# A change to a kernel

A Trainium2 kernel in Tile. Each change is traced through the code before it is run; then its result is given, and at the end why.

## The reference

~~~python
import math
import jax, jax.numpy as jnp
from jax import lax
import numpy as np
D_MODEL = 1024
BATCH = 1
SEQ = 512
DEPTH = 1
D_CONV = 1024
CONV_K = 31
D_RNN = 1280
LRU_HEADS = 16
LRU_BLOCK = D_RNN // LRU_HEADS
LRU_CONV_K = 4
LRU_C = 8.0
D_FF = ((int(math.ceil(8 * D_MODEL / 3)) + 255) // 256) * 256
IN_SPLITS = (2 * D_CONV, D_RNN, D_RNN, D_MODEL, D_MODEL)
D_IN = sum(IN_SPLITS)
EPS = 1e-6
kernel_name = "hybrid_conformer_conv_rglru_gated_block"
def rmsnorm(x, g):
    xf = x.astype(jnp.float32)
    y = xf * lax.rsqrt(jnp.mean(xf * xf, axis=-1, keepdims=True) + EPS)
    return (y * g.astype(jnp.float32)).astype(x.dtype)
def layernorm(x, g, b):
    xf = x.astype(jnp.float32)
    mu = jnp.mean(xf, axis=-1, keepdims=True)
    xc = xf - mu
    var = jnp.mean(xc * xc, axis=-1, keepdims=True)
    y = xc * lax.rsqrt(var + EPS) * g.astype(jnp.float32) + b.astype(jnp.float32)
    return y.astype(x.dtype)
def causal_depthwise_conv(u, w, b):
    k, c = w.shape
    u_pad = jnp.pad(u, ((0, 0), (k - 1, 0), (0, 0)))
    y = lax.conv_general_dilated(
        u_pad, w[:, None, :].astype(u.dtype), window_strides=(1,), padding='VALID',
        dimension_numbers=('NWC', 'WIO', 'NWC'), feature_group_count=c)
    return y + b.astype(u.dtype)
def _linear_recurrence_combine(left, right):
    a1, b1 = left
    a2, b2 = right
    return a1 * a2, a2 * b1 + b2
def rg_lru(xb, wa, ba, wx, bx, lam):
    bsz, s, d = xb.shape
    xf = xb.astype(jnp.float32)
    xh = xf.reshape(bsz, s, LRU_HEADS, LRU_BLOCK)
    r = jax.nn.sigmoid(jnp.einsum('bshi,hij->bshj', xh, wa.astype(jnp.float32)).reshape(bsz, s, d)
                       + ba.astype(jnp.float32))
    i = jax.nn.sigmoid(jnp.einsum('bshi,hij->bshj', xh, wx.astype(jnp.float32)).reshape(bsz, s, d)
                       + bx.astype(jnp.float32))
    log_a = -LRU_C * r * jax.nn.softplus(-lam.astype(jnp.float32))
    a = jnp.exp(log_a)
    mult = jnp.sqrt(-jnp.expm1(2.0 * log_a))
    bterm = mult * (i * xf)
    _, h = lax.associative_scan(_linear_recurrence_combine, (a, bterm), axis=1)
    return h.astype(xb.dtype)
def setup_inputs(seed: int = 0) -> dict:
    key = jax.random.key(seed)
    ks = jax.random.split(key, 32)
    f32 = jnp.float32
    L = DEPTH
    def nrm(k, shape, fan_in, scale=1.0):
        return jax.random.normal(k, shape, f32) * (scale * fan_in ** -0.5)
    def small(k, shape, s=0.02):
        return jax.random.normal(k, shape, f32) * s
    x = jax.random.normal(ks[0], (BATCH, SEQ, D_MODEL), f32)
    a0 = jax.random.uniform(ks[16], (L, D_RNN), f32, 0.9, 0.999)
    lru_lambda = jnp.log(a0) - jnp.log1p(-a0)
    return {
        "x": x,
        "norm1_g": 1.0 + small(ks[1], (L, D_MODEL)),
        "w_in": nrm(ks[2], (L, D_MODEL, D_IN), D_MODEL),
        "b_in": small(ks[3], (L, D_IN)),
        "conv_dw_w": nrm(ks[4], (L, CONV_K, D_CONV), CONV_K),
        "conv_dw_b": small(ks[5], (L, D_CONV)),
        "conv_ln_g": 1.0 + small(ks[6], (L, D_CONV)),
        "conv_ln_b": small(ks[7], (L, D_CONV)),
        "conv_w_out": nrm(ks[8], (L, D_CONV, D_MODEL), D_CONV),
        "conv_b_out": small(ks[9], (L, D_MODEL)),
        "lru_conv_w": nrm(ks[10], (L, LRU_CONV_K, D_RNN), LRU_CONV_K),
        "lru_conv_b": small(ks[11], (L, D_RNN)),
        "lru_wa": nrm(ks[12], (L, LRU_HEADS, LRU_BLOCK, LRU_BLOCK), LRU_BLOCK),
        "lru_ba": small(ks[13], (L, D_RNN)),
        "lru_wx": nrm(ks[14], (L, LRU_HEADS, LRU_BLOCK, LRU_BLOCK), LRU_BLOCK),
        "lru_bx": small(ks[15], (L, D_RNN)),
        "lru_lambda": lru_lambda,
        "lru_w_out": nrm(ks[17], (L, D_RNN, D_MODEL), D_RNN),
        "w_mix_out": nrm(ks[18], (L, D_MODEL, D_MODEL), D_MODEL),
        "norm2_g": 1.0 + small(ks[19], (L, D_MODEL)),
        "ffn_w1": nrm(ks[20], (L, D_MODEL, D_FF), D_MODEL),
        "ffn_w3": nrm(ks[21], (L, D_MODEL, D_FF), D_MODEL),
        "ffn_w2": nrm(ks[22], (L, D_FF, D_MODEL), D_FF),
        "norm_f_g": 1.0 + small(ks[23], (D_MODEL,)),
    }
def reference(x, norm1_g, w_in, b_in, conv_dw_w, conv_dw_b, conv_ln_g, conv_ln_b,
              conv_w_out, conv_b_out, lru_conv_w, lru_conv_b, lru_wa, lru_ba, lru_wx,
              lru_bx, lru_lambda, lru_w_out, w_mix_out, norm2_g, ffn_w1, ffn_w3, ffn_w2,
              norm_f_g):
    split_idx = list(np.cumsum(IN_SPLITS)[:-1])
    for l in range(DEPTH):
        h = rmsnorm(x, norm1_g[l])
        z = h @ w_in[l] + b_in[l]
        z_glu, z_rx, z_rg, z_ga, z_gb = jnp.split(z, split_idx, axis=-1)
        u = z_glu[..., :D_CONV] * jax.nn.sigmoid(z_glu[..., D_CONV:])
        u = causal_depthwise_conv(u, conv_dw_w[l], conv_dw_b[l])
        u = jax.nn.silu(layernorm(u, conv_ln_g[l], conv_ln_b[l]))
        y_a = u @ conv_w_out[l] + conv_b_out[l]
        xb = causal_depthwise_conv(z_rx, lru_conv_w[l], lru_conv_b[l])
        hb = rg_lru(xb, lru_wa[l], lru_ba[l], lru_wx[l], lru_bx[l], lru_lambda[l])
        y_b = (hb * jax.nn.gelu(z_rg, approximate=True)) @ lru_w_out[l]
        m = jax.nn.sigmoid(z_ga) * y_a + jax.nn.sigmoid(z_gb) * y_b
        x = x + m @ w_mix_out[l]
        h = rmsnorm(x, norm2_g[l])
        x = x + (jax.nn.silu(h @ ffn_w1[l]) * (h @ ffn_w3[l])) @ ffn_w2[l]
    return rmsnorm(x, norm_f_g)
_drawn_inputs = setup_inputs
def setup_inputs(seed=0):
    import zlib
    import numpy as np
    out = dict(_drawn_inputs(seed))
    spreads = {}
    factors = {'norm1_g': 5.179,
     'b_in': 2.971,
     'conv_dw_b': 16.362,
     'conv_ln_g': 40.078,
     'conv_ln_b': 42.212,
     'conv_b_out': 30.379,
     'lru_conv_b': 11.073,
     'lru_ba': 41.321,
     'lru_bx': 35.742,
     'norm2_g': 16.303,
     'norm_f_g': 24.489}
    for name, (base, spread) in spreads.items():
        noise = np.random.default_rng([zlib.crc32(name.encode()), seed]).standard_normal(out[name].shape)
        drawn = base * np.exp(spread * noise) if base else spread * noise
        out[name] = __import__('jax').numpy.asarray(drawn.astype(out[name].dtype))
    for name, factor in factors.items():
        out[name] = (out[name] * factor).astype(out[name].dtype)
    return out
~~~

## The kernel

This version passes the check below. Parts that the changes do not touch are left out, as marked.

~~~python
from contextlib import ExitStack, nullcontext
import concourse.bass as bass
import concourse.tile as tile
from concourse import mybir
from concourse.masks import make_identity
from concourse._compat import with_exitstack
F32 = mybir.dt.float32
F32R = mybir.dt.float32r
AF = mybir.ActivationFunctionType
ALU = mybir.AluOpType
P = 128
T = 512
D = 1024
DC = 1024
DR = 1280
DF = 2816
KC = 31
KL = 4
EPS = 1e-6
LRU_C = 8.0
NH, HB = 16, 80
NT = T // P
ND = D // P
NR = DR // P
NF = DF // P
SLOTS, SHORT = 61, 5
RAW = 4
HL = 5
AHEAD = 4
WARM, WARM_LATER = 13, 5
PACK = HB // 2
ROWS_G = HB + PACK
MEAN_LAG, LAG = 9, 7
LANE_IN, LANE_OUT, XB_LAG, STEP_ROOM, LOAD_AHEAD, GATE_LAG = 3, 0, 1, 8.3, 2, 2
WIDE = 3
SEVEN = (1, 2, 3, 4, 5, 6, 7, 8, 9, 10)
BEGUN, BEGUN_LATER = (1, 2), (3,)
SUMS_AT, SUMS_EVERY, OUT_SUMS_EVERY = 3, 1, 2
MIX_LATE_LAG, LATE_LAG = 2, 8
KEPT = {2: 1, 3: 2, 4: 3, 5: 4, 6: 5, 7: 6, 8: 7, 9: 7, 10: 7}
ROWS = [
    ("norm1_g", 8), ("b_in", 52), ("conv_dw_b", 8), ("conv_ln_g", 8), ("conv_ln_b", 8),
    ("conv_b_out", 8), ("lru_conv_b", 10),
    ("lru_lambda", 10), ("norm2_g", 8), ("lru_conv_w", 40),
    ("conv_dw_w", 248),
]
def head_rows(h):
    c0, c1, out = HB * h, HB * h + HB, []
    while c0 < c1:
        n = min(c1, P * (c0 // P + 1)) - c0
        out.append((c0 // P, c0 % P, c0 - HB * h, n))
        c0 += n
    return out
@with_exitstack
def tile_block(ctx, tc, a, out):
    nc = tc.nc
    pool = lambda name, bufs, **k: ctx.enter_context(tc.tile_pool(name=name, bufs=bufs, **k))
# ... lines 58 to 63 left out
    def tiles(tag, bufs):
        p_ = pool(tag, bufs)
        return lambda name, dtype=F32: p_.tile([P, T], dtype, tag=tag, name=name)
    longt, shortt = tiles("long", SLOTS), tiles("short", SHORT)
    def pairt(name, dtype=F32R):
        return longt(f"{name}h", dtype), longt(f"{name}l", dtype)
    def bank(name):
        return psum.tile([P, T], F32, tag="mm", name=name)
    def bank2(name):
        return psum2.tile([P, T], F32, tag="cv", name=name)
    vec, act, pe, pool_e = nc.vector, nc.scalar, nc.tensor, nc.gpsimd
    add = lambda o, x, y: vec.tensor_tensor(out=o, in0=x, in1=y, op=ALU.add)
    newest = {}
    put_off = []
    def sub(eng, o, x, y):
        return eng.tensor_tensor(out=o, in0=x, in1=y, op=ALU.subtract)
    def split_to(h, l, full, eng, copy=act.copy):
        copy(h, full)
        if eng is None:
            put_off.append((l, full, h.bitcast(F32)))
            return h, l
        last = sub(eng, l, full, h.bitcast(F32))
        newest["sub" if eng is pool_e else "low"] = last.ins
        return h, l
    def first_parts(h, l, full):
        for cs in (slice(0, T), slice(T, 2 * T)):
            (pool_e.tensor_copy if cs.start else act.copy)(h[:, cs], full[:, cs])
            newest["sub"] = sub(pool_e, l[:, cs], full[:, cs], h[:, cs].bitcast(F32)).ins
        return h, l
    def copy_halves(h, full):
        act.copy(h[:, :T], full[:, :T])
        act.copy(h[:, T:], full[:, T:])
    def lows_put_off(behind):
        while put_off:
            with tc.issue_after(behind):
                sub(vec, *put_off.pop(0))
    def split(name, full, eng, p_=None, copy=act.copy):
        p_ = p_ or pairt(name)
        return split_to(*p_, full, eng, copy)
# ... lines 103 to 105 left out
    loaded_raw = {}
    def wchunk(key, src, kt, cols, where="hl", lo=pool_e, after=None):
        chunks.append((key, src, kt, cols, where, lo, after))
    def load_chunk(i):
        key, src, kt, cols = chunks[i][:4]
        raw = raws.tile([P, 1024], F32, tag="raw", name=f"raw_{key}")
        if i == 0:
            for k in range(0, kt, 4):
                nc.sync.dma_start(raw[:, k * cols : (k + 4) * cols].rearrange("p (k n) -> p k n", k=4), src[:, k : k + 4, :])
        elif callable(src):
            src(raw)
        else:
            newest["load"] = newest["any"] = nc.sync.dma_start(raw[:, : kt * cols].rearrange("p (k n) -> p k n", k=kt), src).ins
        loaded_raw[i] = raw
    def emit_chunk():
        key, src, kt, cols, where, lo, after = chunks[emitted[0]]
# ... lines 122 to 127 left out
        if where == "gate":
            hl = hls.tile([P, 2, 1024], F32R, tag="hl", name=f"hl_{key}")
# ... lines 130 to 132 left out
        elif where == "hl":
            hl = hls.tile([P, 2, 1024], F32R, tag="hl", name=f"hl_{key}")
            if emitted[0] == 1:
                h, l = first_parts(hl[:, 0, :n], hl[:, 1, :n], rv)
            else:
                h, l = split_to(hl[:, 0, :n], hl[:, 1, :n], rv, lo, act.copy if emitted[0] > 2 else copy_halves)
            held[key] = (h.rearrange("p (k n) -> p k n", k=kt), l.rearrange("p (k n) -> p k n", k=kt))
        else:
            held[key] = [
                split_to(longt(f"{key}h{i}", F32R), longt(f"{key}l{i}", F32R), rv[:, i * T : (i + 1) * T], lo)
                for i in range(2)
            ]
    def emit_to(n):
        while emitted[0] < min(len(chunks), n):
            emit_chunk()
    def weights(key, ahead=AHEAD):
        i = next(i for i, c in enumerate(chunks) if c[0] == key)
        emit_to(i + 1 + ahead)
        newest["at"] = i
        return held.pop(key)
    w_in = a["w_in"][0].rearrange("(k p) n -> p k n", p=P)
    def w_in_chunk(m):
        wchunk(f"in{m}", w_in[:, :, m * P : (m + 1) * P], ND, P, lo=vec if len(chunks) == 1 else pool_e)
    GLU, RX, RG, GA, GB = 0, 16, 26, 36, 44
    gate_view = lambda v: v.rearrange("p (g e m n) -> p g e m n", g=2, e=2, m=2)
    def gate_chunk(q):
        def load(raw):
            v = gate_view(raw[:, :640])
            for g, name in enumerate(("lru_wa", "lru_wx")):
                w = a[name][0, 2 * q : 2 * q + 2]
                nc.sync.dma_start(v[PACK:ROWS_G, g, :, 0, :], w.rearrange("h r c -> r h c"))
                nc.sync.dma_start(v[:PACK, g].rearrange("p e m n -> p (e m) n"), w.rearrange("h (m r) c -> r (h m) c", m=2))
        def below(rv, h):
            x, y_ = (gate_view(v)[:ROWS_G] for v in (rv, h))
            act.copy(y_[:, :, :, 0, :], x[:, :, :, 0, :])
            sub(pool_e, y_[:, :, :, 1, :], x[:, :, :, 0, :], y_[:, :, :, 0, :].bitcast(F32))
            newest["sub"] = pool_e.tensor_copy(y_[:PACK, :, :, 1, :], x[:PACK, :, :, 1, :]).ins
        wchunk(f"gate{q}", load, 1, 640, where="gate", after=below)
    ORDER = """u0 u1 rx0 rx1 gb0 rx2 u2 gb1 h0 rx3 h1 h2 u3 rx4 h3 u4 h4 gb2 h5 rx5 h6 rg0 rx6 h7 u5 rx7 h8 gb3 rg1 rg2 rx8 h9 h10 rg3 gb4 u6 h11 rx9 h12 u7 h13 gb5 rg4 rg5 rg6 ga0 gb6 h14 ga1 gb7 ga2 rg7 h15 ga3 rg8 ga4 ga5 rg9 ga6 ga7""".split()
    ORDER = [(t.rstrip("0123456789"), int(t.lstrip("abcdefghijklmnopqrstuvwxyz"))) for t in ORDER]
    for kind, j in ORDER:
        if kind == "h":
            if j % 2 == 0:
                gate_chunk(j // 2)
        elif kind == "u":
            w_in_chunk(GLU + j)
            w_in_chunk(GLU + 8 + j)
        elif kind not in ("r", "g"):
            w_in_chunk({"rx": RX, "rg": RG, "gb": GB, "ga": GA}[kind] + j)
    lru_out = a["lru_w_out"][0].rearrange("(k p) n -> p k n", p=P)
    for j in range(8):
        for hf in range(2):
            wchunk(f"lo{j}_{hf}", lru_out[:, 5 * hf : 5 * hf + 5, j * P : (j + 1) * P], 5, P, lo=vec)
    conv_out = a["conv_w_out"][0].rearrange("(k p) n -> p k n", p=P)
    for j in [0, 4, 1, 5, 2, 6, 3, 7]:
        wchunk(f"co{j}", conv_out[:, :, j * P : (j + 1) * P], ND, P, lo=vec)
    dram = ctx.enter_context(tc.tile_pool(name="dram", bufs=1, space=bass.MemoryType.DRAM))
    IN_PLACE = ("t2", "t1", "t4", "t3")
    class Quartered:
        def __init__(self, name, w, kh, lo, parts=(), on_pool=(), put_off=()):
            self.name, self.w, self.kh = name, w, kh
            self.tile = lambda k, i: k + kh * i
            self.parts = {n: [None] * kh for n in parts}
            self.all_sums = {n: dram.tile([P, kh, T], F32, tag=f"{name}{n}", name=f"{name}{n}") for n in IN_PLACE if n not in parts}
            self.sums = {(n, k): v[:, k, :] for n, v in self.all_sums.items() for k in range(kh)}
            self.at = {}
            def quarter(n, k):
                if n[0] == "t":
                    return self.sums[n, k]
                i, h = int(n[1]) - 1, int(n[2]) - 1
                return w[:, self.tile(k, i), h * T : (h + 1) * T]
            def chunk(key, of):
                def load(raw_t):
                    for i, q in enumerate(of):
                        nc.sync.dma_start(raw_t[:, i * T : (i + 1) * T], quarter(*q))
                for i, q in enumerate(of):
                    self.at[q] = (f"{name}{key}", i)
                wchunk(f"{name}{key}", load, len(of), T, lo=None if key in put_off else pool_e if key in on_pool else lo)
            for p_ in (("b11", "t1", "b21"), ("t2", "t3", "b22"), ("t4",)):
                p_ = [n for n in p_ if n not in parts]
                for k in range(kh):
# ... lines 214 to 217 left out
        def order(self):
            return [self.tile(k, i) for k in range(self.kh) for i in range(2)]
        def get(self, k, *names, ahead=AHEAD):
            out = []
            for n in names:
                if n in self.parts:
                    out.append(self.parts[n][k])
                    continue
                key, i = self.at[n, k]
                if key not in self.loaded:
                    self.loaded[key] = weights(key, ahead)
                h, l = self.loaded[key]
                out.append((h[:, i, :], l[:, i, :]))
            return out
        loaded = {}
        def make_sums(self, k):
            q = [raws.tile([P, 1024], F32, tag="raw", name=f"{self.name}ws{k}_{i}") for i in range(2)]
            for i, v in enumerate(q):
                nc.sync.dma_start(v, self.w[:, self.tile(k, i), :])
            (q11, q12), (q21, q22) = ((v[:, :T], v[:, T:]) for v in q)
            add(q22, q22, q12)
            add(q12, q12, q11)
            add(q11, q22, q11)
            add(q21, q21, q11)
            for n, v in (("t1", q12), ("t2", q11), ("t3", q22), ("t4", q21)):
                if n in self.parts:
                    self.parts[n][k] = split(f"{self.name}{n}{k}", v, vec)
                else:
                    nc.sync.dma_start(self.sums[n, k], v)
    mixq = Quartered("mx", a["w_mix_out"][0].rearrange("(k p) n -> p k n", p=P), ND // 2, vec, ("t1", "t4"), put_off=("b22_2",))
    w1 = a["ffn_w1"][0].rearrange("(k p) n -> p k n", p=P)
    w3 = a["ffn_w3"][0].rearrange("(k p) n -> p k n", p=P)
    KF = NF // 2
    f_sums = {(n, i): dram.tile([P, 4, KF * P], F32, tag=f"fs{n}{i}", name=f"fs{n}{i}") for n in IN_PLACE for i in range(2)}
    f_cols = slice(min(SEVEN) * P, KF * P)
    def dram_sums(quarter, sums):
        b11, b12, b21, b22 = (quarter(i, h) for i in range(2) for h in range(2))
        t1, t2, t3, t4 = (sums[n] for n in ("t1", "t2", "t3", "t4"))
        copy = lambda o, x: pool_e.dma_start(o, x)
        plus = lambda o, x: pool_e.dma_start(o, x, accum_op=ALU.add)
        return [[(copy, t3, b12), (plus, t3, b22), (copy, t2, t3), (plus, t2, b11), (copy, t4, t2), (plus, t4, b21)], [(copy, t1, b11), (plus, t1, b12)]]
    def f_jobs():
        lists = []
        for c in range(4):
            for i, w_ in enumerate((w1, w3)):
                quarter = lambda q, h: w_[:, 4 * q + c, h * KF * P + f_cols.start : h * KF * P + f_cols.stop]
                lists += dram_sums(quarter, {n: f_sums[n, i][:, c, f_cols] for n in IN_PLACE})
        return lists
    def out_jobs():
        lists = []
        for k0 in range(0, KF, 3):
            k1 = min(k0 + 3, KF)
            quarter = lambda q, h: outq.w[:, q * KF + k0 : q * KF + k1, h * T : (h + 1) * T]
            lists += dram_sums(quarter, {n: v[:, k0:k1, :] for n, v in outq.all_sums.items()})
        return lists
    def in_turn(lists, width):
        lists = list(lists)
        active = []
        while lists or active:
            while lists and len(active) < width:
                active.append(lists.pop(0))
            for l in list(active):
                yield l.pop(0)
                if not l:
                    active.remove(l)
    def f_quarter(n, k, w_, c0, c1):
        c, j = 4 * (int(n[1]) - 1), k + KF * (int(n[2]) - 1)
        return w_[:, c + c0 : c + c1, j * P : (j + 1) * P]
    def f_both(n, k, lo=vec):
        def load(raw_t):
            for i, w_ in enumerate((w1, w3)):
                if n[0] == "b":
                    src = f_quarter(n, k, w_, 0, 4)
                else:
                    src = f_sums[n, i][:, :, k * P : (k + 1) * P]
                newest["any"] = nc.sync.dma_start(raw_t[:, i * T : (i + 1) * T].rearrange("p (k n) -> p k n", k=4), src).ins
        wchunk(f"f{n}_{k}", load, 8, P, lo=lo)
    def make_sums():
        f, o = in_turn(f_jobs(), 4), in_turn(out_jobs(), 4)
        n = 0
        for jobs, every in ((f, SUMS_EVERY), (o, OUT_SUMS_EVERY)):
            for eng, dst, src in jobs:
                while n < SUMS_AT or n % every:
                    n += 1
                    yield
                with tc.issue_after(newest["sub"]):
                    eng(dst, src)
                n += 1
                yield
    for k in BEGUN:
        for n in ("b11", "b21"):
            f_both(n, k, pool_e if (n, k) == ("b11", 2) else None if k == BEGUN[0] else vec)
    for k in BEGUN:
        f_both("t4", k, vec if k == BEGUN[0] else pool_e)
    for k in range(KF):
        if k in BEGUN + BEGUN_LATER:
            for n in ("b22", "t2", "t1", "t3"):
                f_both(n, k)
        elif k in SEVEN:
            for n in ("b11", "b21", "b22", "t2", "t1", "t3", "t4"):
                f_both(n, k)
        else:
            for j in (k, k + KF):
                wchunk(f"f1_{j}", w1[:, :, j * P : (j + 1) * P], ND, P, lo=vec if j else pool_e)
                wchunk(f"f3_{j}", w3[:, :, j * P : (j + 1) * P], ND, P, lo=vec)
            if k + 1 in SEVEN:
                for j in BEGUN_LATER:
                    for n in ("b11", "b21", "t4"):
                        f_both(n, j)
    outq = Quartered("o", a["ffn_w2"][0].rearrange("(k p) n -> p k n", p=P), NF // 2, vec, on_pool=("t4_6",))
    x2_kept = [[dram.tile([P, T], F32, tag=f"x2k{t}{h}", name=f"x2k{t}{h}") for h in range(2)] for t in range(NT)]
    n_rows = sum(n for _, n in ROWS)
    n_first = ROWS[0][1]
    par = consts.tile([P, n_rows], F32, name="par")
    row_at = lambda c: (0, c) if c < n_first else (1 + (c - n_first) // P, (c - n_first) % P)
    at, col, parts = 0, {}, []
    for name, n in ROWS:
        col[name] = at
        src = a[name]
        src = src.rearrange("l k (c p) -> (l k c) p", p=P) if len(src.shape) == 3 else src.rearrange("l (c p) -> (l c) p", p=P)
        done = 0
        while done < n:
            m = min(n - done, P - row_at(at + done)[1])
            parts.append((at + done, m, src[done : done + m, :]))
            done += m
        at += n
    rowt = [longt(f"rows{b}") for b in range(row_at(n_rows - 1)[0] + 1)]
    h_row = 2 * NH
    assert 0 < (n_rows - n_first) % P <= h_row
    pool_e.memset(rowt[-1][: 2 * h_row, :P], 0.0)
    def load_head_rows():
        for g, name in enumerate(("lru_ba", "lru_bx")):
            nc.sync.dma_start(rowt[-1][h_row + g * NH : h_row + (g + 1) * NH, :HB], a[name][0].rearrange("(h p) -> h p", p=HB))
    def load_rows(i, queue=nc.sync):
        lo, m, src = parts[i]
        b, r = row_at(lo)
        queue.dma_start(rowt[b][r : r + m, :P], src)
    x_nat = a["x"].rearrange("b (t p) d -> p (b t) d", p=P)
    wide = [wsums.tile([P, 1024], F32, tag="wsum", name=f"x{t}") for t in range(WIDE)]
    xt = [[w[:, :T], w[:, T:]] for w in wide] + [[longt(f"x{t}{h}") for h in range(2)] for t in range(WIDE, NT)]
    def load_x(t):
        if t < WIDE:
            nc.sync.dma_start(wide[t], x_nat[:, t, :])
            return
        for h in range(2):
            nc.sync.dma_start(xt[t][h], x_nat[:, t, h * T : (h + 1) * T])
    eps_t = consts.tile([P, 1], F32, name="eps_t")
    vec.memset(eps_t, EPS)
    warm = consts.tile([P, 1], F32, name="warm")
    act.activation(warm, eps_t, AF.Sqrt)
    first = [i for i, (lo, _, _) in enumerate(parts) if lo < n_first]
    for i in first:
        load_rows(i, nc.scalar)
    bh = consts.tile([HB, 2 * NH], F32, name="bh")
    ident = consts.tile([P, P], F32, name="ident")
    make_identity(nc, ident)
    ones = consts.tile([P, P], F32, name="ones")
    vec.memset(ones, 1.0)
    onesr = consts.tile([P, P], F32R, name="onesr")
    act.copy(onesr, ones)
    wp = bank2("warm")
    def warm_products(n):
        for _ in range(n):
            pe.matmul(wp[:, :P], ones, ones, start=True, stop=True)
# ... lines 382 to 384 left out
    def rows_turned(c0, c1, pt=None):
        if pt is None:
            pt = bank2(f"par_ps{c0}")
        for c in range(c0, c1, P):
            m = 2 * h_row if c0 and c1 - c <= h_row else min(P, c1 - c)
            pe.transpose(pt[:, c - c0 : c - c0 + m], rowt[row_at(c)[0]][:m, :P], ident[:m, :m])
        at = c - c0 + h_row
        (vec.tensor_copy if c0 else act.copy)(par[:, c0:c1], pt[:, : c1 - c0])
        if c0:
            act.activation(bh, pt[:HB, at : at + h_row], AF.Copy, scale=0.5)
    def pc(name, i):
        return par[:, col[name] + i : col[name] + i + 1]
    def mm3(ps, ws, xs, lo_last=False):
        n = 3 * len(ws)
        i = 0
        three = [((wh, xh), (wh, xl), (wl, xh)) for (wh, wl), (xh, xl) in zip(ws, xs)]
        if lo_last:
            three = [q[:2] for q in three] + [q[2:] for q in three]
        for l, r in (q for qs in three for q in qs):
            pe.matmul(ps, l, r, start=i == 0, stop=i == n - 1)
            i += 1
    def w_tiles(key, kt, ahead=AHEAD):
        h, l = weights(key, ahead)
        return [(h[:, k, :], l[:, k, :]) for k in range(kt)]
    stats = consts.tile([P, 3 * NT, 3], F32, name="stats")
    n_stats = [0]
    def rstd_mean(ss):
        vec.tensor_scalar(out=ss[:, 0:1], in0=ss[:, 0:1], scalar1=1.0 / D, scalar2=EPS, op0=ALU.mult, op1=ALU.add)
    def rstd_begin(half, junk, mean=True):
        i = n_stats[0]
        n_stats[0] += 1
        ss, r = stats[:, i, :2], stats[:, i, 2:3]
        act.activation(junk, half, AF.Square, accum_out=ss[:, 0:1])
        if mean:
            rstd_mean(ss)
        return ss, r
    def rstd_end(begun, half, junk, invert=True):
        ss, r = begun
        act.activation(junk, half, AF.Square, accum_out=ss[:, 1:2])
        newest["root"] = act.activation(r, ss[:, 1:2], AF.Sqrt, scale=1.0 / D, bias=ss[:, 0:1]).ins
        if invert:
            vec.reciprocal(r, r)
        return r
    def rstd_of(halves, junk, between=None):
        begun = rstd_begin(halves[0], junk[0])
        if between:
            between()
        return rstd_end(begun, halves[1], junk[1])
    def turn_half(name, rows, gname, dest, hf, bk, some):
        cs = slice(hf * 256, hf * 256 + 256)
        for c in some:
            ps = bk[c % len(bk)](f"{name}{hf}{c}")
            for t in range(2):
                src = rows[2 * hf + t][c // 4][:, (c % 4) * P : (c % 4 + 1) * P]
                pe.transpose(ps[:, t * P : (t + 1) * P], src, ident)
            g = pc(gname, c)
            h, l = (v[:, cs] for v in dest[c])
            last_h = act.activation(h, ps[:, :256], AF.Copy, scale=g)
            last = vec.scalar_tensor_tensor(out=l, in0=ps[:, :256], scalar=g, in1=h.bitcast(F32), op0=ALU.mult, op1=ALU.subtract)
        return last_h.ins, last.ins
    def spot(c, ps):
        return ((c % 4, c // 4 * 256), ((0, 1, 2, 3, 4, 5, 6, 4)[c], c == 7 and 256))[len(ps) == 7]
    def turn_rows(t, ps, at=0, n=None):
        for c in range(ND) if n is None else (0, 1, 2, 3, 4, 7, 5, 6)[at : at + n]:
            b, at = spot(c, ps)
            at += P * (t % 2)
            pe.transpose(ps[b][:, at : at + P], xt[t][c // 4][:, (c % 4) * P : (c % 4 + 1) * P], ident)
    def turned_parts(hf, ps, some=range(ND)):
        cs = slice(hf * 256, hf * 256 + 256)
        for c in some:
            g = pc("norm1_g", c)
            b, at = spot(c, ps)
            p_ = ps[b][:, at : at + 256]
            h, l = (v[:, cs] for v in h1p[c])
            act.activation(h, p_, AF.Copy, scale=g)
            vec.scalar_tensor_tensor(out=l, in0=p_, scalar=g, in1=h.bitcast(F32), op0=ALU.mult, op1=ALU.subtract)
    def parts_of(pair_tiles, cs=slice(0, T)):
        return [(h[:, cs], l[:, cs]) for h, l in pair_tiles]
    h1p = [pairt(f"h1{c}") for c in range(ND)]
    def half_sum(t):
        i = n_stats[0]
        n_stats[0] += 1
        ss, r = stats[:, i, :2], stats[:, i, 2:3]
        vec.tensor_tensor_reduce(out=shortt(f"n1j{t}1"), in0=xt[t][1], in1=xt[t][1], scale=1.0 / D, scalar=EPS, op0=ALU.mult, op1=ALU.add, accum_out=ss[:, 1:2])
        return ss, r
    def root(t, begun):
        ss, r = begun
        act.activation(shortt(f"n1j{t}0"), xt[t][0], AF.Square, accum_out=ss[:, 0:1])
        act.activation(r, ss[:, 0:1], AF.Sqrt, scale=1.0 / D, bias=ss[:, 1:2])
        return r
    def scale_part(t, cs, r):
        vec.tensor_scalar(out=xt[t][0][:, cs], in0=xt[t][0][:, cs], scalar1=r, scalar2=None, op0=ALU.mult)
    def first_sums(t):
        return root(t, half_sum(t))
    def scale_half(t, h, r, on_act=False):
        if on_act:
            act.activation(xt[t][h], xt[t][h], AF.Copy, scale=r)
        else:
            vec.tensor_scalar(out=xt[t][h], in0=xt[t][h], scalar1=r, scalar2=None, op0=ALU.mult)
    HALVES = [slice(0, 256), slice(256, 512)]
    EARLY = 2
    EARLY_IN = [(GLU + j + 8 * o) for j in range(EARLY) for o in range(2)]
    early = []
    def early_first(between):
        m = EARLY_IN[0]
        early.append((m, w_tiles(f"in{m}", ND, 0), bank(f"z{m}")))
        _, ws, ps = early[0]
# ... lines 492 to 494 left out
        for n, (m, c) in enumerate(order):
# ... lines 496 to 498 left out
            if n == 0:
                between()
    def early_mm(i, hf):
        m = EARLY_IN[i]
        if hf == 0:
            early.append((m, w_tiles(f"in{m}", ND, 0), bank(f"z{m}")))
        _, ws, ps = early[i]
        mm3(ps[:, HALVES[hf]], ws, parts_of(h1p, HALVES[hf]), lo_last=hf == 0)
    def early_whole(i):
        m = EARLY_IN[i]
        early.append((m, w_tiles(f"in{m}", ND, 0), bank(f"z{m}")))
        mm3(early[i][2], early[i][1], parts_of(h1p), lo_last=True)
    ET = mybir.EngineType
# ... lines 512 to 568 left out
    sm = consts.tile([P, 4, NR], F32, name="sm")
    c4, c8 = (consts.tile([P, NR], F32, name=n) for n in ("c4", "c8"))
# ... lines 571 to 574 left out
        lo, e, s, s2 = (sm[:, i, :] for i in range(4))
        vec.tensor_scalar(out=neg, in0=lam, scalar1=-1.0, scalar2=None, op0=ALU.mult)
        vec.tensor_tensor(out=ab, in0=lam, in1=neg, op=ALU.max)
        vec.tensor_scalar(out=lo, in0=neg, scalar1=0.0, scalar2=None, op0=ALU.max)
# ... lines 579 to 581 left out
        vec.tensor_tensor(out=s, in0=inv, in1=e, op=ALU.mult)
# ... lines 583 to 587 left out
        vec.scalar_tensor_tensor(out=po, in0=po, scalar=1.0, in1=s, op0=ALU.add, op1=ALU.mult)
        vec.scalar_tensor_tensor(out=po, in0=po, scalar=2.0, in1=lo, op0=ALU.mult, op1=ALU.add)
        vec.tensor_scalar(out=c8, in0=po, scalar1=-LRU_C / 2, scalar2=None, op0=ALU.mult)
        vec.tensor_scalar(out=c4, in0=po, scalar1=-LRU_C / 4, scalar2=None, op0=ALU.mult)
    def b_in(m):
        return pc("b_in", m)
    ready = {m: ps for m, _, ps in early}
    def in_mm(m):
        if m in ready:
            return ready.pop(m)
        ws = w_tiles(f"in{m}", ND, 0)
        ps = bank(f"z{m}")
        mm3(ps, ws, h1)
        return ps
# ... lines 602 to 604 left out
    def dw(c, s):
        return pc("conv_dw_w", (KC - 1 - s) * 8 + c)
# ... lines 607 to 627 left out
    def column_mean(name, tot, scale):
        ps = bank2(f"{name}p")
        for i, v in enumerate(tot):
            pe.matmul(ps, onesr, v, start=i == 0, stop=i == 1)
        act.activation(ps, ps, AF.Copy, scale=scale)
        return ps
# ... lines 634 to 636 left out
        for _ in range(MEAN_LAG):
# ... lines 638 to 651 left out
        for _ in range(LAG):
# ... lines 653 to 656 left out
        for _ in range(6):
# ... lines 658 to 666 left out
    def beside_one():
        for _ in range(4 * len(lanes)):
            lane = lanes.pop(0)
            made = next(lane, None)
            if made is not None:
                lanes.append(lane)
            if made:
                return True
            if not lanes:
                break
        return not lanes and next(norm, False)
    def run_beside(n):
        for _ in range(n):
            if not beside_one():
                break
            room[0] -= 1
    def later(steps, after=0):
        held_back.append([at_step[0] + after, steps])
    def run_due():
# ... lines 686 to 688 left out
        while active:
            for entry in list(active):
                wait = next(entry[1], None)
                if wait is None or wait:
                    active.remove(entry)
                if wait:
# ... lines 695 to 697 left out
    def stt(cost=1, **k):
        room[0] -= cost
        return vec.scalar_tensor_tensor(**k)
    def tt(cost=1, **k):
        room[0] -= cost
        return vec.tensor_tensor(**k)
    def step(base, j):
        ps = in_mm(base + j)
        at_step[0] += 1
        room[0] = min(room[0], 0) + STEP_ROOM
        return ps
    def end_step():
        load_ahead()
        run_due()
        cast_ahead()
        run_beside(int(max(room[0], 0)))
    def move(f, *args):
        f(*args)
        yield 0
    def glu(j, pv, pg):
        act.activation(pv, pv, AF.Identity, scale=0.5, bias=b_in(GLU + j))
        sg = shortt(f"sg{j}")
        act.activation(sg, pg, AF.Tanh, scale=0.5, bias=b_in(GLU + 8 + j))
        yield 0
        uj = longt(f"u{j}")
        stt(out=uj, in0=sg, scalar=1.0, in1=pv, op0=ALU.add, op1=ALU.mult)
        u.append(uj)
# ... lines 725 to 764 left out
    def heads(h, banks):
        for g, ps in enumerate(banks):
            t = longt(f"tg{h}_{g}")
            act.activation(t[:HB], ps[:HB], AF.Tanh, scale=0.5, bias=bh[:, g * NH + h : g * NH + h + 1])
            later(move(turn_back, h, g, t), 1)
            yield 0
    def turn_back(h, g, t):
        for tl, r, o, n in head_rows(h):
            if (tl, g) not in turned_back:
                turned_back[tl, g] = longt(f"th{tl}_{g}")
            nc.sync.dma_start(turned_back[tl, g][r : r + n, :], t[o : o + n, :])
            rows_back[tl] = rows_back.get(tl, 0) + n
            if rows_back[tl] == 2 * P:
                later(gates(tl), GATE_LAG)
    head_chunk = [None]
    def head_mms(h):
        if h % 2 == 0:
            head_chunk[0] = gate_view(weights(f"gate{h // 2}", 0))
        assert h in gathered
        banks = []
        for g in range(2):
            ps = bank(f"g{h}_{g}")
            for m in range(2):
                pe.matmul(ps[:HB], head_chunk[0][:ROWS_G, g, h % 2, m, :], ext[h][m][:ROWS_G], start=m == 0, stop=m == 1)
            banks.append(ps)
        return banks
    def gates(j):
        th, i_ = (turned_back.pop((j, g)) for g in range(2))
        r_ = bank(f"gr{j}")
        A = longt(f"ea{j}")
# ... lines 795 to 807 left out
    def cast_ahead():
        to = min(newest["at"] + AHEAD, emitted[0] + 2)
        emit_to(to)
    def load_ahead():
        at = newest["at"] + AHEAD
        for i in range(at, at + LOAD_AHEAD):
            if i < len(chunks) and i not in loaded_raw and i >= emitted[0]:
                load_chunk(i)
    rec, scanned = {}, []
    def recur(j):
        A, m2 = rec.pop(j)
        mu = bank(f"mu{j}")
        act.activation(mu, m2, AF.Sqrt, scale=-0.0625)
        yield 0
        yield 0
        yield 0
        tt(out=mu, in0=xb[j], in1=mu, op=ALU.mult)
        yield 0
        room[0] -= 2
        vec.tensor_tensor_scan(xb[j], A, mu, 0.0, op0=ALU.mult, op1=ALU.add)
        scanned.append(j)
    sgb, sga = [None] * 8, [None] * 8
    def sig(base, j, ps, dest, name):
        dest[j] = longt(f"{name}{j}")
        act.activation(dest[j], ps, AF.Sigmoid, bias=b_in(base + j))
        yield 0
    def half_sig(j, ps):
        sgb[j] = longt(f"sgb{j}")
        act.activation(sgb[j], ps, AF.Tanh, scale=0.5, bias=b_in(GB + j))
        yield 0
    y = [None] * NR
    def rg(j, ps):
        while j not in scanned:
            yield 1
        act.activation(ps, ps, AF.Gelu_apprx_tanh, bias=b_in(RG + j))
# ... lines 843 to 852 left out
        y[j] = p_
    f_sums_steps = make_sums()
    with tc.manual_schedule(engines={ET.PE, ET.Activation, ET.DVE, ET.SP}):
        for kind, j in ORDER:
            next(f_sums_steps, None)
            if kind == "u" and j < EARLY:
                for _ in glu(j, in_mm(GLU + j), in_mm(GLU + 8 + j)):
                    pass
                run_beside(2)
                emit_to(emitted[0] + 2)
# ... lines 863 to 873 left out
            elif kind == "ga":
                later(sig(GA, j, step(GA, j), sga, "sga"), 1)
            elif kind == "h":
                later(heads(j, head_mms(j)))
                continue
            end_step()
        while held_back:
            at_step[0] += 1
            run_due()
    for j in range(8):
        ws = w_tiles(f"lo{j}_0", 5) + w_tiles(f"lo{j}_1", 5)
        ps = bank(f"yb{j}")
        mm3(ps, ws, y)
        vec.scalar_tensor_tensor(out=sgb[j], in0=sgb[j], scalar=1.0, in1=ps, op0=ALU.add, op1=ALU.mult)
        run_beside(7)
        next(f_sums_steps, None)
        if j in (2, 4, 6):
            mixq.make_sums(j // 2 - 1)
    yb = sgb
    run_beside(1000)
    LO, HI = HALVES
    class Sevenfold:
        def __init__(self, q, lag=0, behind=False):
            self.lag, self.kept, self.behind = lag, 0, behind
            self.q, self.uv, self.ops, self.waiting = q, [], [], []
            self.name, self.kh = q.name, q.kh
        def tile(self, j, make):
            k, i = j % self.kh, j // self.kh
            if i == 0:
                self.uv.append((longt(f"{self.name}u{k}"), longt(f"{self.name}v{k}")))
            for dst, cs in zip(self.uv[k], HALVES):
                make(cs, dst[:, HALVES[i]])
            if i:
                self.waiting.append((k, *self.uv[k]))
                self.release(self.kept)
        def release(self, keep=0):
            while len(self.waiting) > keep:
                self.pair(*self.waiting.pop(0))
        def pair(self, k, ua, va):
            n = self.name
            u_ = split(f"{n}us{k}", ua, vec)
            s1 = shortt(f"{n}s1{k}")[:, LO]
            sub(vec, s1, va[:, LO], va[:, HI])
            sp = longt(f"{n}s1p{k}", F32R)
            split_to(sp[:, LO], sp[:, HI], s1, vec)
            e = longt(f"{n}e{k}")
            sub(vec, e[:, HI], ua[:, LO], va[:, LO])
            sub(vec, va[:, LO], s1, ua[:, LO])
            add(e[:, LO], ua[:, HI], va[:, LO])
            self.ops.append((u_, sp, e, va))
        def product(self, banks, i, x_, w_, start, stop, again=False, cs=slice(0, T)):
            (xh, xl), (wh, wl) = x_, w_
            ts = slice(i * P, (i + 1) * P)
            for n, (l_, r_) in enumerate(((xh, wh), (xh, wl), (xl, wh))):
                pe.matmul(banks[i][:, cs], l_[:, ts], r_[:, cs], start=start and n == 0, stop=stop and n == 2, skip_group_check=again)
        def run(self, sums, begun, end):
# ... lines 930 to 934 left out
            def split_late():
                k = len(late)
                if k < kh:
                    late.append((split(f"{n}eb{k}", self.ops[k][2], vec), split(f"{n}vb{k}", self.ops[k][3], vec)))
# ... lines 939 to 955 left out
            def second(k, wb22, wt2, wt3):
                e, va = late[k]
                todo = [(r7, quarter(e, HI), wt3), (r1, quarter(va, LO), wt2), (r2, quarter(e, LO), wb22)]
                ends = k == kh - 1
                order = [(r, i) for i in range(2) for r in (1, 2)] + [(0, 0), (0, 1)] if ends else [(r, i) for r in range(3) for i in range(2)]
                for r, i in order:
                    self.product(todo[r][0], i, *todo[r][1:], r != 1 and k == 0, ends, r == 1)
            def third(i, ks, closing=kh - 1, cs=slice(0, T), banks=None, opening=None):
                for k in ks:
                    self.product(banks or r1, i, quarter(late[k][1], HI), *get(k, "t4"), k == opening, k == closing, not banks, cs)
            for k in range(kh - 1):
                second(k, *get(k, "b22", "t2", "t3"))
                split_late()
                if k == 0 or k == kh - 2:
                    lows_put_off(newest["low"] if k else last_sum)
                if k == 0:
# ... lines 972 to 974 left out
            act.activation(warm, late[-1][1][0][:, :1].bitcast(F32), AF.Sqrt, scale=0.0, bias=eps_t)
            last = get(kh - 1, "b22", "t2", "t3", ahead=AHEAD - 1)
            end(lambda: second(kh - 1, *last), plus, less, r1, r2, r7, third)
    m7 = Sevenfold(mixq, MIX_LATE_LAG, True)
    for n, j in enumerate(mixq.order()):
        ws = w_tiles(f"co{j}", ND)
        ps = bank(f"ya{j}")
        mm3(ps, ws, un)
        o = sga[j]
        vec.scalar_tensor_tensor(out=o, in0=ps, scalar=pc("conv_b_out", j), in1=o, op0=ALU.add, op1=ALU.mult)
        m7.tile(j, lambda cs, dst: add(dst, o[:, cs], yb[j][:, cs]))
        if n == 0:
            mixq.make_sums(3)
        if n == 5:
            x2 = [[longt(f"x2{t}{h}") for h in range(2)] for t in range(NT)]
            for t in range(NT):
                for h in range(2):
                    nc.sync.dma_start(x2[t][h], x_nat[:, t, h * T : (h + 1) * T])
        next(f_sums_steps, None)
    for _ in f_sums_steps:
        pass
    h2p = [pairt(f"h2{c}") for c in range(ND)]
    xs = []
    f_full = []
    def full(dst, c, cs):
        newest["full"] = pool_e.tensor_tensor(out=dst, in0=h2p[c][0][:, cs].bitcast(F32), in1=h2p[c][1][:, cs].bitcast(F32), op=ALU.add).ins
    def mix_end(second, plus, less, r1, r2, r7, third):
        sc = [[longt(f"xs{t}{h}") for h in range(2)] for t in range(NT)]
        xs.extend(sc)
        begun = [rstd_begin(x2[t][0], sc[t][0], False) for t in range(2)]
        def scale(t, i, r):
            newest["scaled"] = vec.tensor_scalar(out=sc[t][i], in0=x2[t][i], scalar1=r, scalar2=None, op0=ALU.mult).ins
        def scaled(t, h, some=(0, 1)):
            r = rstd_end(begun[t], x2[t][h], sc[t][h])
            for i in range(2):
                if i in some:
                    scale(t, i, r)
                nc.sync.dma_start(x2_kept[t][i][:, :], x2[t][i])
            return r
        with tc.manual_schedule(engines={ET.PE, ET.Activation, ET.DVE}):
# ... lines 1015 to 1028 left out
            for q in range(2):
                turn_half("th", xs, "norm2_g", h2p, 0, [bank, bank2], range(4 * q, 4 * q + 4))
                for i in range(2):
                    third(i, [2 + q])
            for c in range(ND):
                f_full.append(longt(f"hf{c}"))
                full(f_full[c][:, LO], c, LO)
            for i in range(2):
# ... lines 1037 to 1046 left out
    def ffn_out(j, p1, p3):
        s_ = shortt(f"si{j}")
        act.activation(s_, p1, AF.Silu)
        def make(cs, dst):
            newest["now"] = vec.tensor_tensor(out=dst, in0=s_[:, cs], in1=p3[:, cs], op=ALU.mult).ins
        o7.tile(j, make)
# ... lines 1053 to 1070 left out
    def f_product(k, got, ps, x_, w_, again=False, ahead=AHEAD, between=None):
        got[w_] = weights(f"f{w_}_{k}", ahead)
        for i in range(2):
            h, l = (v[:, 4 * i : 4 * i + 4, :] for v in got[w_])
            for c, (xh, xl) in enumerate(f_in[x_]):
                for m, (lw, rx_) in enumerate(((h, xh), (h, xl), (l, xh))):
                    pe.matmul(
                        ps[:, HALVES[i]], lw[:, c, :], rx_, start=not (again or i or c or m),
                        stop=bool(i and c == 3 and m == 2), skip_group_check=True,
                    )
            if i == 0 and between:
                between()
    left = []
    def left_over(behind):
        while left:
            with tc.issue_after(behind):
                out_of(*left.pop(0))
    def out_of(c, dst):
        act.activation(c[:, LO], c[:, LO], AF.Silu)
        newest["now"] = vec.tensor_tensor(out=dst, in0=c[:, LO], in1=c[:, HI], op=ALU.mult).ins
    class Seven:
        def __init__(self, k):
            self.k, self.got, self.c21 = k, {}, None
            self.uv = longt(f"ou{k}"), longt(f"ov{k}")
        def half(self, bank_2=bank2, between=None, **kw):
            k = self.k
            self.r1, self.r2 = bank(f"fr1_{k}"), bank_2(f"fr2_{k}")
            f_product(k, self.got, self.r1, "a11", "b11", **kw)
            if not between:
                self.copy()
            f_product(k, self.got, self.r2, "a12", "b21", between=between, **kw)
        def copy(self):
            self.c11 = shortt(f"c11_{self.k}")
            left_over(act.copy(self.c11, self.r1).ins)
        def first(self, wait=False):
            add(self.c11, self.r2, self.c11)
            if wait:
                left.append((self.c11, self.uv[0][:, LO]))
            else:
                out_of(self.c11, self.uv[0][:, LO])
        def fourth(self, c):
            if c == 0:
                self.t4, self.r4 = weights(f"ft4_{self.k}", 0), bank(f"fr4_{self.k}")
            xh, xl = f_in["a22"][c]
            for i in range(2):
                h, l = (v[:, 4 * i + c, :] for v in self.t4)
                for m, (lw, rx_) in enumerate(((h, xh), (h, xl), (l, xh))):
                    pe.matmul(self.r4[:, HALVES[i]], lw, rx_, start=not (i or c or m), stop=bool(i and c == 3 and m == 2), skip_group_check=True)
        def fourth_end(self):
            self.c21 = longt(f"c21_{self.k}")
            act.copy(self.c21, self.r4)
        def rest(self):
            k, got, r1, (u_, v_) = self.k, self.got, self.r1, self.uv
            r3, r5, r7 = bank(f"fr3_{k}"), bank2(f"fr5_{k}"), bank(f"fr7_{k}")
            f_product(k, got, r3, "s4", "b22")
            f_product(k, got, r1, "s2", "t2", True)
            q = shortt(f"q_{k}")
            left_over(act.copy(q, r1).ins)
            f_product(k, got, r5, "s1", "t1")
            sub(vec, q, r5, q)
            c12 = shortt(f"c12_{k}")
            add(c12, r3, q)
            out_of(c12, u_[:, HI])
            o7.release(KEPT.get(k, 0))
            f_product(k, got, r7, "s3", "t3")
            c21 = self.c21
            if c21 is None:
                c21 = shortt(f"c21_{k}")
                act.copy(c21, r7)
            else:
                add(c21, r1, c21)
                add(c21, r7, c21)
            sub(vec, q, q, r7)
            out_of(q, v_[:, HI])
            if self.c21 is None:
                f_product(k, got, r1, "a22", "t4", True)
                add(c21, r1, c21)
            if k + 1 in SEVEN and k + 1 not in BEGUN + BEGUN_LATER:
                left.append((c21, v_[:, LO]))
            else:
# ... lines 1151 to 1185 left out
    for k in range(KF):
# ... lines 1187 to 1194 left out
        o7.release(KEPT.get(k, 0))
        o7.kept = KEPT.get(k, 0)
        for j in (k, k + KF):
            p1, p3 = bank(f"f1_{j}"), bank(f"f3_{j}")
            mm3(p1, w_tiles(f"f1_{j}", ND), h2)
            mm3(p3, w_tiles(f"f3_{j}", ND), h2)
            ffn_out(j, p1, p3)
        if k + 1 in SEVEN:
            for j in BEGUN_LATER:
                b = begun[j] = Seven(j)
                b.half()
                b.first()
                for c in range(4):
                    b.fourth(c)
                b.fourth_end()
    x2 = [[longt(f"x2b{t}{h}") for h in range(2)] for t in range(NT)]
    gf = pairt("gf", F32)
    o_nat = out.rearrange("b (t p) d -> p (b t) d", p=P)
    def loads(k):
        o7.release(max(len(o7.waiting) - 1, 0))
        if 2 <= k < 10:
            t, h = divmod(k - 2, 2)
            nc.sync.dma_start(x2[t][h], x2_kept[t][h][:, :])
        elif k == 10:
            for h in range(2):
                nc.sync.dma_start(gf[h], a["norm_f_g"][h * T : (h + 1) * T].partition_broadcast(P))
    def finish(t):
        o = [shortt(f"of{t}{i}") for i in range(2)]
        def scaled(i):
            vec.tensor_tensor(out=o[i], in0=x2[t][i], in1=gf[i], op=ALU.mult)
        def between():
            for i in range(2):
                scaled(i)
        r = rstd_of(x2[t], [bank2(f"jk{t}{i}") for i in range(2)], between)
        vec.tensor_scalar(out=o[1], in0=o[1], scalar1=r, scalar2=None, op0=ALU.mult)
        act.activation(o[0], o[0], AF.Copy, scale=r)
        for i in (1, 0):
            nc.sync.dma_start(o_nat[:, t, i * T : (i + 1) * T], o[i])
    def finish_both(plus, r1, third, ks):
        split = ks[-2]
        to = lambda cs, b_: add(x2[3][0][:, cs], b_[:, cs], x2[3][0][:, cs])
        with tc.manual_schedule(engines={ET.PE, ET.Activation, ET.DVE, ET.SP}):
# ... lines 1237 to 1258 left out
            act.activation(jk[1][1][:, LO], x_[:, LO], AF.Square, accum_out=ss[:, 1:2])
            pool_e.tensor_tensor(out=o[3][0][:, LO], in0=x_[:, LO], in1=gf[0][:, LO], op=ALU.mult)
            to(HI, r1[1])
            vec.tensor_tensor_reduce(out=o[3][0][:, HI], in0=x_[:, HI], in1=x_[:, HI], scale=1.0 / D, scalar=ss[:, 0:1], op0=ALU.mult, op1=ALU.add, accum_out=r3)
# ... lines 1263 to 1289 left out
_INS = [
# ... lines 1291 to 1295 left out
_OUTS = [((1, T, D), "float32")]
def kernel(**inputs):
# ... lines 1298 to 1304 left out
    for name in _INS:
        arr = _np.ascontiguousarray(inputs[name])
        arrays[f"in_{name}_dram"] = arr
        args[name] = nc.dram_tensor(f"in_{name}_dram", arr.shape, _mybir.dt.from_np(arr.dtype), kind="ExternalInput").ap()
    outs = [
        nc.dram_tensor(f"out_{i}_dram", shape, _mybir.dt.from_np(_np.dtype(dtype)), kind="ExternalOutput").ap()
# ... lines 1311 to 1317 left out
~~~

## The check

Each version is built for the chip and then run in the instruction-level simulator with its race detector on. The run must end, and the outputs must be finite and agree with the reference within bounds. A version can fail by a data race, a semaphore race, a deadlock, NaN or inf, wrong values, a read of memory that it has not written, or a refusal by the build. The simulator fills memory that was never written with NaN and refuses most reads of bytes that still belong to an earlier tile. Tile gives a tile its slot at its first write; tiles of one tag take their slots in the order in which the code first writes them, while other ready work may be reordered; a deadlock over slots is found when the kernel is built. The race detector takes semaphore waits and drains, with what follows from them, as order. Queue order serves between TensorE's matmuls and transposes, except in the row-tile case below; on another engine it does not order a compute instruction's write after an earlier compute instruction's read, whatever the distance. It also counts as data races, when nothing orders them, two engines on one PSUM bank and 32-partition quadrant, reads included; two matmuls from different row tiles of one tiling mode into one bank and quadrant; and two Pool instructions in which different Q7 cores both read or both write the same 16 partitions, the cores being counted from each operand's start partition. A wait on an engine's compute instruction covers its earlier compute instructions. Most reads of SBUF or PSUM bytes last written under another tensor's name are refused, padding included.

## Change 1, to the kernel above

~~~diff
--- before.py
+++ after.py
@@ -35,7 +35,7 @@
 WIDE = 3
 SEVEN = (1, 2, 3, 4, 5, 6, 7, 8, 9, 10)
 BEGUN, BEGUN_LATER = (1, 2), (3,)
-SUMS_AT, SUMS_EVERY, OUT_SUMS_EVERY = 3, 1, 2
+SUMS_AT = 3
 MIX_LATE_LAG, LATE_LAG = 2, 8
 KEPT = {2: 1, 3: 2, 4: 3, 5: 4, 6: 5, 7: 6, 8: 7, 9: 7, 10: 7}
 ROWS = [
@@ -182,10 +182,10 @@
     lru_out = a["lru_w_out"][0].rearrange("(k p) n -> p k n", p=P)
     for j in range(8):
         for hf in range(2):
-            wchunk(f"lo{j}_{hf}", lru_out[:, 5 * hf : 5 * hf + 5, j * P : (j + 1) * P], 5, P, lo=vec)
+            wchunk(f"lo{j}_{hf}", lru_out[:, 5 * hf : 5 * hf + 5, j * P : (j + 1) * P], 5, P)
     conv_out = a["conv_w_out"][0].rearrange("(k p) n -> p k n", p=P)
     for j in [0, 4, 1, 5, 2, 6, 3, 7]:
-        wchunk(f"co{j}", conv_out[:, :, j * P : (j + 1) * P], ND, P, lo=vec)
+        wchunk(f"co{j}", conv_out[:, :, j * P : (j + 1) * P], ND, P)
     dram = ctx.enter_context(tc.tile_pool(name="dram", bufs=1, space=bass.MemoryType.DRAM))
     IN_PLACE = ("t2", "t1", "t4", "t3")
     class Quartered:
@@ -293,16 +293,12 @@
                 newest["any"] = nc.sync.dma_start(raw_t[:, i * T : (i + 1) * T].rearrange("p (k n) -> p k n", k=4), src).ins
         wchunk(f"f{n}_{k}", load, 8, P, lo=lo)
     def make_sums():
-        f, o = in_turn(f_jobs(), 4), in_turn(out_jobs(), 4)
-        n = 0
-        for jobs, every in ((f, SUMS_EVERY), (o, OUT_SUMS_EVERY)):
-            for eng, dst, src in jobs:
-                while n < SUMS_AT or n % every:
-                    n += 1
-                    yield
+        for _ in range(SUMS_AT):
+            yield
+        for jobs in (f_jobs(), out_jobs()):
+            for start, dst, src in in_turn(jobs, 4):
                 with tc.issue_after(newest["sub"]):
-                    eng(dst, src)
-                n += 1
+                    start(dst, src)
                 yield
     for k in BEGUN:
         for n in ("b11", "b21"):
@@ -315,7 +311,7 @@
                 f_both(n, k)
         elif k in SEVEN:
             for n in ("b11", "b21", "b22", "t2", "t1", "t3", "t4"):
-                f_both(n, k)
+                f_both(n, k, pool_e if n in ("b22", "t3") else vec)
         else:
             for j in (k, k + KF):
                 wchunk(f"f1_{j}", w1[:, :, j * P : (j + 1) * P], ND, P, lo=vec if j else pool_e)
@@ -991,8 +987,6 @@
                 for h in range(2):
                     nc.sync.dma_start(x2[t][h], x_nat[:, t, h * T : (h + 1) * T])
         next(f_sums_steps, None)
-    for _ in f_sums_steps:
-        pass
     h2p = [pairt(f"h2{c}") for c in range(ND)]
     xs = []
     f_full = []
@@ -1123,6 +1117,7 @@
             k, got, r1, (u_, v_) = self.k, self.got, self.r1, self.uv
             r3, r5, r7 = bank(f"fr3_{k}"), bank2(f"fr5_{k}"), bank(f"fr7_{k}")
             f_product(k, got, r3, "s4", "b22")
+            next(f_sums_steps, None)
             f_product(k, got, r1, "s2", "t2", True)
             q = shortt(f"q_{k}")
             left_over(act.copy(q, r1).ins)
@@ -1132,6 +1127,7 @@
             add(c12, r3, q)
             out_of(c12, u_[:, HI])
             o7.release(KEPT.get(k, 0))
+            next(f_sums_steps, None)
             f_product(k, got, r7, "s3", "t3")
             c21 = self.c21
             if c21 is None:
@@ -1207,6 +1203,7 @@
                 for c in range(4):
                     b.fourth(c)
                 b.fourth_end()
+    assert next(f_sums_steps, None) is None
     x2 = [[longt(f"x2b{t}{h}") for h in range(2)] for t in range(NT)]
     gf = pairt("gf", F32)
     o_nat = out.rearrange("b (t p) d -> p (b t) d", p=P)
~~~

### Trace

1. The diff, hunk by hunk.
- `SUMS_EVERY` and `OUT_SUMS_EVERY` go. `SUMS_AT = 3` stays.
- The `lo*` and `co*` chunks lose `lo=vec`, so their low parts take `wchunk`'s default, `pool_e`. The tags `raw` and `hl` are unchanged.
- `make_sums` becomes three empty yields, then one job and one yield each. It writes the DRAM tiles `f_sums` and `outq.all_sums`.
- For `SEVEN` values outside `BEGUN + BEGUN_LATER`, `b22` and `t3` have their low parts made on `pool_e`.
- The drain `for _ in f_sums_steps: pass` before `h2p` is removed.
- `rest` gains two `next(f_sums_steps, None)` calls.
- An `assert next(f_sums_steps, None) is None` is placed before `x2b`.

2. Constants. Does any reader of `SUMS_EVERY` or `OUT_SUMS_EVERY` survive? The only printed reader was the old loop in `make_sums`, which is replaced. Nothing printed is left with an undefined name.

3. Low parts on Pool. `split_to` does `last = sub(eng, l, full, h.bitcast(F32))`. For a `co` chunk the operands are `rv` (raw, F32, SBUF), `h` (hl, SBUF) and `l` (hl, SBUF). The Trainium skill's PSUM page bars GpSimd from PSUM, and no operand here lies there. All three start at partition 0 and cover 128 partitions, so each Q7 core works on its own sixteen. Legal.

The key set changes from `newest["low"]` to `newest["sub"]`. Is `newest["low"]` still set before `lows_put_off(newest["low"] if k else last_sum)`? The chunk `in0` is created with `lo=vec`, and `mixq.make_sums` calls `split(..., v, vec)`, which sets it. `Sevenfold.pair` sets it as well. No missing key.

The `SEVEN` change goes through the same path with `where="hl"` and the same shapes, [P, 1024]. The part of `emit_chunk` that prepares `rv` is left out, but the operand names are printed. `issue_after(newest["sub"])` always names an instruction traced earlier, so a DMA on the Pool queue placed behind it makes no backward edge.

4. How many jobs are there? `dram_sums` returns two lists, of six and of two jobs. `f_jobs` runs c = 0..3 and i = 0, 1: 8 × 8 = 64 jobs. `out_jobs` takes `range(0, 11, 3)`, that is k0 = 0, 3, 6, 9: 4 × 8 = 32 jobs. The total is 96. With three empty yields first, call number 3 + q to `next` runs job q. Job 96 needs call 99.

5. How many calls are there? The `ORDER` loop calls once at its top, before the `continue` of the `h` branch. The entries are 8 u + 10 rx + 8 gb + 16 h + 10 rg + 8 ga = 60. The string, counted in tens, also gives 60. The `lo` loop adds 8, making 68. The `co` loop adds 8, making 76. `rest` adds 2 for each k in `SEVEN`, which has ten values, so 20 more: 96. The assertion's own `next` is call 97. This takes `rest` once per `SEVEN` value; its caller is among the left-out lines after `for k in range(KF):`. Some branches of the `ORDER` loop are left out too, and no printed line suggests a further call there.

6. First question on order: are the `f_sums` complete before they are read? Job 64 runs in call 67, the seventh trip (j = 6) of the `lo` loop. The `f` chunks come after all `co` chunks and after mixq's chunks. From `lo6`, emission reaches only AHEAD = 4 chunks beyond the one requested, which is still within `lo` and `co`. Every f load is traced after its writers, and Tile records the dependency on the DRAM tile. Closed.

7. Does the assertion enforce completion? The generator executes bare `yield`, so every live step returns `None`. The exhausted default is also `None`. The assertion is therefore true at call 97 whether or not the generator has finished. It runs job 97 − 3 = 94 and stops there. Jobs 95 and 96 are still unissued, and no later printed line advances `f_sums_steps`. The old drain, which would have issued them, is gone.

8. Which jobs are these? They are out jobs 31 and 32. `in_turn(out_jobs, 4)` is run by hand, with L for six-job lists and M for two-job lists.
- Rounds 1 and 2: L0, M0, L1, M1, 8 jobs. M0 and M1 end.
- Rounds 3 and 4: L0, L1, L2, M2, 16 jobs. M2 ends.
- Rounds 5 and 6: L0, L1, L2, L3, 24 jobs. L0 and L1 end.
- Rounds 7 and 8: L2, L3, M3, 30 jobs. L2 and M3 end.
- Two are left, both of L3: `(copy, t4, t2), (plus, t4, b21)`.

`in_turn` iterates over `list(active)`, so removal skips none. L3 has k0 = 9 and k1 = 11, so the skipped jobs write `outq.all_sums["t4"][:, 9:11, :]`. The copy, not merely the accumulate, is missing. Those DRAM bytes have no writer at all.

9. Are they read? `outq` is built with `parts=()`, so `t4` is in `all_sums`, and `quarter` returns `self.sums[n, k]` for names starting with t. `__init__` makes a `("t4",)` group over all `k in range(kh)`, kh = 11 (its inner lines are partly left out). `Sevenfold.third` calls `*get(k, "t4")`, and the fourth product is needed for every k of the contraction. `on_pool=("t4_6",)` confirms that outq's t4 chunks exist. Chunks holding k = 9 and 10 are therefore loaded by `nc.sync.dma_start(raw_t..., quarter(*q))` from bytes never written. `make_sums` of `Quartered` could write them, but the printed calls are only on `mixq`. No other writer is printed.

10. Could an earlier out sum be read too soon? At the last `rest` (k = 10), emission reaches a few chunks past the final f chunk. These are o chunks holding b11, t1 and b21 for small k. M0, which writes t1 for k = 0..2, finished in round 2 (jobs 66 to 72). M3 ends with job 94, issued by the assertion's call, before the output products. Closed; only t4 at k = 9, 10 is missing.

11. Remaining places. The removed drain carried no wait of its own, since Tile makes the semaphores. Pool accumulates on one sum are ordered through the DRAM tile's dependencies. No new tile or slot appears, so a slot deadlock is unlikely.

12. Weighing. The certain fault is the count: 99 steps needed, 97 taken, and an assertion that cannot fail. The load of t4 for k = 9 and 10 reads never-written DRAM, which the simulator holds as NaN. It would go on through the split into the last products if the read itself were not stopped. The read is met first, ahead of any NaN in an output, so the forecast is a read of unwritten memory, with NaN the nearest alternative. The remaining doubt is a further call in a left-out line.

Verdict before the run: it reads memory that it has not written, or goes out of bounds (chance of passing: 6 in 100).

### Result

The version produced NaN or inf.

~~~text
NonfiniteError: ot4_93 has 65536 nan elements, 100%
~~~

## Trying a fix

Steps 7 to 9 found this fault. The message's `ot4` is `outq`'s DRAM tile for `t4`; its suffix 93 is likely a tile counter. The 65536 NaN elements are 128 × 512, one k slice of `t4`, left unwritten by the two jobs that never run.

~~~diff
--- before.py
+++ after.py
@@ -1204,5 +1204,7 @@
                     b.fourth(c)
                 b.fourth_end()
-    assert next(f_sums_steps, None) is None
+    for _ in f_sums_steps:
+        pass
+    assert next(f_sums_steps, True)
     x2 = [[longt(f"x2b{t}{h}") for h in range(2)] for t in range(NT)]
     gf = pairt("gf", F32)
~~~

The loop issues whatever jobs remain, three by the count, before any load of `t4` for k = 9 and 10 is traced, so every slice has a writer. The assertion now fails on an unfinished generator. The Pool DMAs take no new slot, and `newest["sub"]` names an earlier instruction. What remains is a second fault hidden by the first, perhaps in the low parts moved to Pool or in a left-out line that loads output chunks earlier. Chance of passing: 88 in 100.

The patched version passed the check.

The run confirms that draining the generator gives every slice of `t4` a writer; it was not a chip run. The patch cures the fault. It gives up only the spreading of the last three jobs. After the loop the assertion can no longer fail, so the drain alone does the work. Further `next` calls in the `lo` loop could supply the missing steps instead. That 93 is a tile counter stays a guess.

## Why change 1 failed

A generator's remaining work is not issued unless something advances it, and Tile can order only instructions that the code has traced. That rule comes from the Python code itself. Before the change, `for _ in f_sums_steps: pass` protected these lines, whatever the number of calls. A chip would be harmed too: the program contains no instruction that writes those sums, and the product would use whatever DRAM held.

The trace in hindsight. The cause was right, but the forecast outcome was not: it named a read of unwritten memory, and the result was NaN. Steps 4, 5, 7 and 8 decided it, and their counts hold.

Step 12 is false in "so the forecast is a read of unwritten memory": the message names `ot4` and not an output, as the step expected, but the check reported its contents as nonfinite, and no refused read.

Step 10 gives M0's finish as "jobs 66 to 72"; M0's own two jobs are 66 and 70.

Step 3 is false in saying that "The chunk `in0` is created with `lo=vec`" and sets `newest["low"]`. The test `len(chunks) == 1` gives `vec` to the second chunk, `in8`, and `emit_chunk` sends `in0` through `first_parts`, which sets only `newest["sub"]`. The key is still set by the `split(..., v, vec)` of `mixq.make_sums`, so the step's conclusion stands.

Steps 5, 9 and 10 leaned on left-out lines (the caller of `rest`, the inside of `__init__`). The first result shows that t4 was left incomplete. The patched version drains whatever remains, so its pass does not test the exact count of calls.

To carry over. When a drain of a work generator is replaced by calls spread over loops, count jobs plus empty yields against calls. Check also that the closing assertion uses a default which a live `yield` cannot return.
